# A change to a kernel

A Trainium2 kernel in raw Bass. Each change is traced through the code before it is run; then its result is given, and at the end why.

## The inputs

From the reference program:

~~~python
D_MODEL = 1024
BATCH = 1
SEQ = 2048
DEPTH = 1
DEC_BATCH = 8
DEC_SEQ = 16
PAST_LEN = 512
CHUNK = 64
QBLOCK = 128
N_HEADS = 8
QK_NOPE = 64
QK_ROPE = 32
V_DIM = 64
Q_LORA = 256
KV_LORA = 256
ROPE_THETA = 10000.0
MLA_WIDTH = N_HEADS * V_DIM
ATTN_SCALE = 1.0 / math.sqrt(QK_NOPE + QK_ROPE)
POOL_WINDOWS = (2, 4, 8, 16)
N_POOL_GROUPS = 4
POOL_WIDTH = D_MODEL - MLA_WIDTH
POOL_GROUP_W = POOL_WIDTH // N_POOL_GROUPS
POOL_HIST = max(POOL_WINDOWS) - 1
IN_WIDTH = Q_LORA + KV_LORA + QK_ROPE + POOL_WIDTH
D_FF = 2816
CONV_W = 3
PLE_DIM = 256
ALPHA = (2 * DEPTH) ** 0.25
BETA = (8 * DEPTH) ** -0.25
LN_EPS = 1e-5
RMS_EPS = 1e-6
NEG = -1e30
kernel_name = "mla_pool_convffn_deepnorm_stream_step"
_drawn_inputs = setup_inputs
def setup_inputs(seed: int = 0) -> dict:
    key = jax.random.key(seed)
    ks = jax.random.split(key, 32)
    f32 = jnp.float32
    nrm = lambda k, shape, std: jax.random.normal(k, shape, f32) * std
    return {
        "x_prompt": nrm(ks[0], (BATCH, SEQ, D_MODEL), 1.0),
        "x_sample": nrm(ks[1], (DEC_BATCH, DEC_SEQ, D_MODEL), 1.0),
        "cache_ckv": nrm(ks[2], (DEPTH, DEC_BATCH, PAST_LEN, KV_LORA), 1.0),
        "cache_krope": nrm(ks[3], (DEPTH, DEC_BATCH, PAST_LEN, QK_ROPE), 1.0),
        "state_pool": nrm(ks[4], (DEPTH, DEC_BATCH, POOL_HIST, POOL_WIDTH), 1.0),
        "state_ffn_conv": nrm(ks[5], (DEPTH, DEC_BATCH, CONV_W - 1, 2 * D_FF), 1.0),
        "p_prompt": nrm(ks[6], (DEPTH, BATCH, SEQ, PLE_DIM), 1.0),
        "p_sample": nrm(ks[7], (DEPTH, DEC_BATCH, DEC_SEQ, PLE_DIM), 1.0),
        "w_in": nrm(ks[8], (DEPTH, D_MODEL, IN_WIDTH), D_MODEL ** -0.5),
        "g_q": 1.0 + nrm(ks[9], (DEPTH, Q_LORA), 0.02),
        "w_q_b": nrm(ks[10], (DEPTH, Q_LORA, N_HEADS * (QK_NOPE + QK_ROPE)), Q_LORA ** -0.5),
        "g_kv": 1.0 + nrm(ks[11], (DEPTH, KV_LORA), 0.02),
        "w_kv_b": nrm(ks[12], (DEPTH, KV_LORA, N_HEADS * (QK_NOPE + V_DIM)), KV_LORA ** -0.5),
        "w_pool": nrm(ks[13], (DEPTH, N_POOL_GROUPS, POOL_GROUP_W, POOL_GROUP_W), POOL_GROUP_W ** -0.5),
        "s_pool": 1.0 + nrm(ks[14], (DEPTH, POOL_WIDTH), 0.02),
        "w_o": nrm(ks[15], (DEPTH, D_MODEL, D_MODEL), BETA * D_MODEL ** -0.5),
        "ln1_g": 1.0 + nrm(ks[16], (DEPTH, D_MODEL), 0.02),
        "ln1_b": nrm(ks[17], (DEPTH, D_MODEL), 0.02),
        "w_up": nrm(ks[18], (DEPTH, D_MODEL, 2 * D_FF), D_MODEL ** -0.5),
        "w_dw": nrm(ks[19], (DEPTH, CONV_W, 2 * D_FF), CONV_W ** -0.5),
        "b_dw": nrm(ks[20], (DEPTH, 2 * D_FF), 0.02),
        "w_down": nrm(ks[21], (DEPTH, D_FF, D_MODEL), BETA * D_FF ** -0.5),
        "w_pg": nrm(ks[22], (DEPTH, D_MODEL, D_MODEL), D_MODEL ** -0.5),
        "w_pe": nrm(ks[23], (DEPTH, PLE_DIM, D_MODEL), BETA * PLE_DIM ** -0.5),
        "ln2_g": 1.0 + nrm(ks[24], (DEPTH, D_MODEL), 0.02),
        "ln2_b": nrm(ks[25], (DEPTH, D_MODEL), 0.02),
    }
def setup_inputs(seed=0):
    import zlib
    import numpy as np
    out = dict(_drawn_inputs(seed))
    spreads = {}
    factors = {'cache_krope': 4.322,
     'g_q': 8.0,
     'g_kv': 2.817,
     's_pool': 8.0,
     'ln1_g': 2.822,
     'ln1_b': 2.811,
     'b_dw': 7.138,
     'ln2_g': 2.847,
     'ln2_b': 2.806}
    for name, (base, spread) in spreads.items():
        noise = np.random.default_rng([zlib.crc32(name.encode()), seed]).standard_normal(out[name].shape)
        drawn = base * np.exp(spread * noise) if base else spread * noise
        out[name] = __import__('jax').numpy.asarray(drawn.astype(out[name].dtype))
    for name, factor in factors.items():
        out[name] = (out[name] * factor).astype(out[name].dtype)
    return out
~~~

## The kernel

This version passes the check below. Parts that the changes do not touch are left out, as marked.

~~~python
from contextlib import ExitStack
import concourse.bass as bass
from concourse import mybir
F32 = mybir.dt.float32
F32R = mybir.dt.float32r
ACT = mybir.ActivationFunctionType
ALU = mybir.AluOpType
AX = mybir.AxisListType
P = 128
D = 1024
KD = D // P
SEQ = 2048
ROWS, NEW, PAST = 8, 16, 512
SAMPLE = ROWS * NEW
TOK = SEQ + SAMPLE
# ... lines 16 to 32 left out
class Arena:
    def __init__(self, nc, ctx, tag):
        self.nc, self.ctx, self.tag = nc, ctx, tag
    def sb(self, name, shape, dt=F32):
        return self.ctx.enter_context(self.nc.sbuf_tensor(f"{self.tag}_{name}", shape, dt))
    def bank(self, name):
        return self.ctx.enter_context(self.nc.psum_tensor(f"{self.tag}_{name}", [P, 512], F32))
    def sem(self, name):
        return self.nc.alloc_semaphore(name=f"{self.tag}_{name}")
def take(eng, met):
    eng.sem_inc(met, 1)
def f32(ap):
    return ap.bitcast(F32)
# ... lines 46 to 71 left out
def project(nc, g, hand, x_pair):
    with ExitStack() as ctx:
        ar = Arena(nc, ctx, "pj")
        sb, bank, sem = ar.sb, ar.bank, ar.sem
# ... lines 76 to 184 left out
        def _(sp):
# ... lines 186 to 195 left out
            def load_x(c, width=CW):
                for k in range(KD):
                    sp.wait_ge(split_lo, x_piece(c, k) - RAW + 1)
                    sp.dma_start(x_from(c, k), g["x_t"][k * P:(k + 1) * P, ds(c * CW, width)])\
                      .then_inc(landed[x_slot(k)], 16)
# ... lines 201 to 548 left out
def heads(nc, g, hand, x_pair):
    assert KEYS // 64 == PAST // 64
    with ExitStack() as ctx:
        ar, ars = Arena(nc, ctx, "hd"), Arena(nc, ctx, "sa")
        sb, sem = ar.sb, ar.sem
# ... lines 554 to 595 left out
        xhi, xlo, first_in = sem("xhi"), sem("xlo"), sem("first_in")
# ... lines 597 to 777 left out
        def _(act):
# ... lines 779 to 787 left out
            def copy(i):
                _, n = UNITS_H[i]
                act.wait_ge(done, i + 1)
                rows, by = (NOPE, SCALE) if n < 8 else (P, 1.0)
                if sample(i):
                    dst = q_s[0:NOPE, n, :]
                else:
                    dst = out[0:rows, ring(i), :]
                    if fills(i):
                        act.wait_ge(stored[ring(i)], 16 * fills(i))
                act.activation(dst, ps[i % H_BANKS][0:rows, 0:width(i)], ACT.Copy, scale=by).then_inc(copied, 1)
# ... lines 799 to 1133 left out
        self.odd = [odd[:, i, :] for i in range(4)]
# ... lines 1135 to 1157 left out
def phase_attend(nc, g):
    with ExitStack() as ctx:
        hand = Handover(nc, ctx)
# ... lines 1161 to 1168 left out
        odd = ar.sb("odd", [P, 4, SEQ], F32R)
# ... lines 1170 to 1176 left out
def attend(nc, g, pre):
    with ExitStack() as ctx:
        ar = Arena(nc, ctx, "at")
        sb, bank, sem = ar.sb, ar.bank, ar.sem
# ... lines 1181 to 1351 left out
        def _(act):
# ... lines 1353 to 1376 left out
            def opening(c):
# ... lines 1378 to 1498 left out
        def _(pe):
# ... lines 1500 to 1521 left out
            def turn(s):
# ... lines 1523 to 1559 left out
            def values(i):
# ... lines 1561 to 1564 left out
                if kt == 0:
                    pe.wait_ge(split_lo, piece(h, PIECES.index(("v", 0))))
# ... lines 1567 to 1598 left out
    pass
TT = TOK // P
# ... lines 1601 to 1607 stand in the diff
        ar = Arena(nc, ctx, "mx")
        sb, bank, sem = ar.sb, ar.bank, ar.sem
# ... lines 1610 to 1631 left out
        sig, prod, summed = sem("sig"), sem("prod"), sem("summed")
        powered = sem("powered")
        st_x, st_y = sem("st_x"), sem("st_y")
        W = pre.pieces + [(rest_hi[:, n, :], rest_lo[:, n, :]) for n in range(7)] + [pre.final]
# ... lines 1636 to 1642 stand in the diff
        idle_m = [m_raw[:, u].rearrange("p k t -> p (k t)") for u in range(2)]
        ahead_raw = {"A11": idle_m[0][:, H[0]], "A12": idle_m[0][:, H[1]], "S1": idle_m[1][:, H[0]],
# ... lines 1645 to 1652 stand in the diff
        slot = [pre.slot(n) for n in range(len(W))]
        def wait_piece(eng, n):
# ... lines 1655 to 1659 left out
        def _(sp):
            sp.sem_inc(st_x, 48)
            sp.sem_inc(st_y, 16)
# ... lines 1663 to 1675 left out
            def load_x(t, u):
                sp.dma_start(x_raw[:, u, :], g["x"][ds(t * P, P), :]).then_inc(x_in[u], 16)
# ... lines 1678 to 1689 left out
            def store_y(t):
                sp.wait_ge(summed, at(t, 1, 0))
                sp.dma_start(g["y0"][ds(t * P, P), :], gate).then_inc(st_y, 16)
# ... lines 1693 to 1746 left out
        def _(pool):
# ... lines 1748 to 1799 left out
            pool.wait_ge(ahead_in["A11"], 16)
            pool.wait_ge(ahead_in["S1"], 16)
            pool.wait_ge(resid, at(TT - 2, 2, 1))
            pool.tensor_tensor(a["S3"], a["A11"], a["S1"], ALU.subtract).then_inc(ahead_sum, 1)
            pool.wait_ge(ahead_sum, 1)
            pool.wait_ge(ahead_in["A22"], 16)
            pool.tensor_tensor(a["S1"], a["S1"], a["A22"], ALU.add).then_inc(ahead_sum, 1)
            pool.wait_ge(ahead_sum, 2)
            pool.tensor_tensor(a["S2"], a["S1"], a["A11"], ALU.subtract).then_inc(ahead_sum, 1)
            form(TT - 2)
            normalise(TT - 1, 0)
            pool.wait_ge(ahead_in["A12"], 16)
            pool.wait_ge(ahead_sum, 3)
            pool.tensor_tensor(a["S4"], a["A12"], a["S2"], ALU.subtract).then_inc(ahead_sum, 1)
            for name in AHEAD_POOL:
                pool.wait_ge(ahead_hi, AHEAD_HIGHS.index(name) + 1)
# ... lines 1816 to 1821 stand in the diff
                act.sem_inc(s, 2 * n)
            def weight(n):
# ... lines 1824 to 1834 left out
            def split_ahead(name):
                if name in AHEAD_SUMS:
                    act.wait_ge(ahead_sum, AHEAD_SUMS.index(name) + 1)
                else:
                    act.wait_ge(ahead_in[name], 16)
                act.wait_ge(mixed, at(TT - 1, 1, 0))
                act.activation(ahead[name][0], ahead_raw[name], ACT.Copy).then_inc(ahead_hi, 1)
# ... lines 1842 to 1878 left out
        def _(dve):
# ... lines 1880 to 1886 left out
            def residual(t, u, fill):
# ... lines 1888 to 1890 left out
                for i in range(2):
                    dve.scalar_tensor_tensor(work[:, u, H[i]], x_raw[:, u, H[i]], ALPHA, ps_m[i][:, :], ALU.mult,
                                             ALU.add).then_inc(resid, 1)
            def statistics(t, u):
# ... lines 1895 to 1901 left out
                dve.tensor_scalar(var_eps[:, u:u + 1], mv[:, u, 1:2], LN_EPS, None, ALU.add).then_inc(eps, 1)
# ... lines 1903 to 1906 left out
            def shift(t, u):
                dve.wait_ge(scaled, at(t, 1, 0))
                dve.tensor_tensor(work[:, u, :], work[:, u, :], ln_b, ALU.add).then_inc(shifted, 1)
# ... lines 1910 to 1916 left out
            def output(t, u):
                for i in range(2):
# ... lines 1919 to 1921 left out
                    dve.tensor_tensor(gate[:, H[i]], gate[:, H[i]], ps_e[i][:, :], ALU.mult).then_inc(prod, 1)
                dve.wait_ge(prod, at(t, 2, 1))
                dve.scalar_tensor_tensor(gate, work[:, u, :], ALPHA, gate, ALU.mult, ALU.add).then_inc(summed, 1)
# ... lines 1925 to 1940 left out
            with dve.Fori(0, 8) as it:
# ... lines 1942 to 1948 stand in the diff
            output(TT - 1, 0)
        @block.tensor
        def _(pe):
            for s, n in ((mixed, 1), (emb, 1), (turned, 2), (gated, 1)):
                pe.sem_inc(s, 2 * n)
# ... lines 1954 to 1967 left out
            def embed(t, u, first=False):
# ... lines 1969 to 1971 left out
                pe.wait_ge(prod, at(t - 1, 2, 1))
# ... lines 1973 to 1977 left out
            def turn(t, u):
# ... lines 1979 to 2018 left out
BLOCKS = (6, 6, 5)
FIRST = (0, 6, 12)
# ... lines 2021 to 2023 left out
PRODUCTS = 7
A11, A12, S2, S1, S3, S4, A22 = range(PRODUCTS)
B11, B21, T2, T1, T3, B22, T4 = range(PRODUCTS)
# ... lines 2027 to 2029 left out
PAIRS_F = FT // 2
LAST = PAIRS_F - 1
# ... lines 2032 to 2041 left out
def token_slot(hand, odd, j):
    if j in (B11, B21):
        return tuple(flat(t)[:, j * XW:(j + 1) * XW] for t in (hand.hi, hand.lo))
    at0 = (0 if j == T2 else 2) * XW
    return flat(odd)[:, at0:at0 + XW], flat(odd)[:, at0 + XW:at0 + 2 * XW]
def operand_rows(g, b, j):
    name, c, width = {B11: ("q_t", 0, 3), B21: ("q_t", 1, 3), B22: ("q_t", 2, 3),
                      T2: ("x1_t", 0, 4), T1: ("x1_t", 1, 4), T3: ("x1_t", 2, 4), T4: ("x1_t", 3, 4)}[j]
    rows = g[name].rearrange("a t -> (a t)").rearrange("(n p c) -> p n c", p=P, c=width * TILE_X)
    return rows[:, FIRST[b]:FIRST[b] + BLOCKS[b], c * TILE_X:(c + 1) * TILE_X]
# ... lines 2052 to 2059 stand in the diff
        ar = Arena(nc, ctx, "ff")
        sb, bank, sem = ar.sb, ar.bank, ar.sem
        w = [weight_slot(w_first, hand, j) for j in range(PRODUCTS)]
        w_raw = sb("w_raw", [P, PRODUCTS + 1, CW])
        x_own = sb("x_own", [P, 6, XW], F32R)
        x_sets = [token_slot(hand, odd, j) for j in (B11, B21, T2, T1)] \
            + [(x_own[:, 2 * n, :], x_own[:, 2 * n + 1, :]) for n in range(3)]
        d_own = sb("d_own", [P, 2, CW], F32R)
        last_odd = odd[:, 3, :]
# ... lines 2069 to 2090 left out
        raw_in = {j: sem(f"raw_in{j}") for j in (A11, A12, S1)}
        sums_in = {j: sem(f"sums_in{j}") for j in SUMS}
# ... lines 2093 to 2099 stand in the diff
        xhi, xlo_dve, xlo_pool = sem("xhi"), sem("xlo_dve"), sem("xlo_pool")
        prod, copied, joined = sem("prod"), sem("copied"), sem("joined")
# ... lines 2102 to 2110 left out
        H = (slice(0, 512), slice(512, 1024))
        def per_f(b, f, per, k):
            return (b * FT + f + 2) * per + k + 1
# ... lines 2114 to 2182 left out
        def _(sp):
            def load_up(b, f, pf, par, at_f, roles):
                for j in roles:
                    nb, nf = following(b, f, -2 if j == A22 else -1)
                    sp.wait_ge(*low_done(nb, nf, j))
                    if nb == 0 and b == 0:
                        take(sp, met)
                        sp.wait_ge(combined, sum_n(nb, nf, {A22: 1, A12: 3}.get(j, 2)))
                        if j == S1 and not (isinstance(f, int) and f == 1):
                            take(sp, met)
                            sp.wait_ge(sums_out[S1], 16 * (f - 1))
# ... lines 2194 to 2206 left out
            def store_sums(f, roles):
                for j in roles:
                    sp.wait_ge(combined, sum_n(0, f, SUMS.index(j)))
                    if not isinstance(f, int):
                        take(sp, met)
                    sp.dma_start(kept(f, j), w_raw[:, j, :]).then_inc(sums_out[j], 16)
            def load_sums(b, f, roles):
                for j in roles:
                    nb, nf = following(b, f, -1)
                    sp.wait_ge(*low_done(nb, nf, j))
# ... lines 2217 to 2223 left out
            def load_down(b, p, at_d, m):
                if m > 0:
                    sp.wait_ge(dlo, down_n(b, p, m - 1))
                elif isinstance(p, int) and p == 0:
                    sp.wait_ge(dlo, down_n(b - 1, LAST, 3))
                else:
                    sp.wait_ge(dlo, down_n(b, p - 1, 3))
                take(sp, met)
                sp.dma_start(d_raw[:, :], piece(at_d, m // 2, CW * (m % 2), CW)).then_inc(d_in, 16)
            def load_x(b, j):
                if b > 0:
                    sp.wait_ge(prod, per_f(b - 1, FT - 1, PRODUCTS, j))
                dst = f32(x_sets[j][1][:, 0:BLOCKS[b] * TILE_X]).rearrange("p (n c) -> p n c", c=TILE_X)
# ... lines 2237 to 2247 stand in the diff
                        here = hist[:, :, 2 * i + s, :]
                        if out:
                            there = g["conv_s"].rearrange("p (s q i) r t -> p s q i (r t)", s=2, i=2)[:, s, :, i, :]
                            sp.dma_start(there, here).then_inc(st_c, 16)
# ... lines 2252 to 2254 left out
            def next_loads(b, f, p, par, at_next, roles):
                nb, nf = following(b, f, 2)
                if nb == 3:
                    return
                for j in roles:
                    if j in SUMS and nb > 0:
# ... lines 2261 to 2294 stand in the diff
            for b in range(3):
                even_loads(b, 0, 0, 2, (-1, 12))
                if b == 0:
                    sp.dma_start(ln_g[:, :], g["ln2_g"]).then_inc(ln_in, 16)
                    sp.dma_start(ln_b[:, :], g["ln2_b"]).then_inc(ln_in, 16)
# ... lines 2300 to 2313 stand in the diff
                odd_loads(b, FT - 1, LAST, 1, (9, 10))
            sp.wait_ge(carried, per_f(2, FT - 1, 2, 1))
            sp.dma_start(g["conv_p"].rearrange("p (s f) t -> p s f t", s=2), carry[:, :, :, :]).then_inc(st_c, 16)
# ... lines 2317 to 2328 stand in the diff
                if j in POOL_W[b]:
                    pool.wait_ge(whi, split_n(b, f, j))
                    pool.tensor_tensor(w[j][1], w_raw[:, j, :], f32(w[j][0]), ALU.subtract).then_inc(wlo_pool, 1)
            def combine(b, f, pf, par, ops=range(4)):
                pb, pf_ = following(b, f, -1)
                def stored(j):
                    if not (isinstance(f, int) and f == 1):
                        pool.wait_ge(sums_out[j], 16 * (f - 1))
                a11, a12, s1, a22 = w_raw[:, A11, :], w_raw[:, A12, :], w_raw[:, S1, :], raw22(par)
                s2, s3, s4 = w_raw[:, S2, :], w_raw[:, S3, :], w_raw[:, S4, :]
                if 0 in ops:
                    pool.wait_ge(combined, sum_n(pb, pf_, 3))
                    pool.wait_ge(raw_in[A11], 16 * (b * FT + f + 1))
                    pool.wait_ge(raw_in[S1], 16 * (b * FT + f + 1))
                    pool.wait_ge(*low_done(pb, pf_, S3))
                    stored(S3)
                    pool.tensor_tensor(s3, a11, s1, ALU.subtract).then_inc(combined, 1)
                    pool.wait_ge(combined, sum_n(b, f, 0))
                    pool.wait_ge(raw_in22[par], 16 * (b * PAIRS_F + pf + 1))
                    pool.tensor_tensor(s1, s1, a22, ALU.add).then_inc(combined, 1)
                    pool.wait_ge(combined, sum_n(b, f, 1))
                    pool.wait_ge(*low_done(pb, pf_, S2))
                    stored(S2)
                    pool.tensor_tensor(s2, s1, a11, ALU.subtract).then_inc(combined, 1)
                if 3 in ops:
                    pool.wait_ge(combined, sum_n(b, f, 2))
                    pool.wait_ge(raw_in[A12], 16 * (b * FT + f + 1))
                    pool.wait_ge(*low_done(pb, pf_, S4))
                    stored(S4)
                    pool.tensor_tensor(s4, a12, s2, ALU.subtract).then_inc(combined, 1)
# ... lines 2359 to 2363 left out
            def tokens(b, roles):
                w_ = BLOCKS[b] * TILE_X
                for j in roles:
                    hi, lo = (t[:, 0:w_] for t in x_sets[j])
                    pool.wait_ge(xhi, PRODUCTS * b + j + 1)
                    pool.tensor_tensor(lo, f32(lo), f32(hi), ALU.subtract).then_inc(xlo_pool, 1)
# ... lines 2370 to 2378 left out
            def scale(b, tiles):
                for t in tiles:
                    pool.wait_ge(centred, FIRST[b] + t + 1)
                    pool.tensor_tensor(y[t], y[t], ln_g[:, :], ALU.mult).then_inc(scaled, 1)
# ... lines 2383 to 2391 stand in the diff
                    if not (isinstance(f, int) and f == FT - 2):
                        combine(0, f + 2, p + 1, 0, (3,))
                else:
                    if not (isinstance(f, int) and f == 0):
                        down_lows(b, p - 1, (3,))
                    weight_low(b, f + 1, S3)
                    if not at_end(b, p):
                        down_lows(b, p, (0,))
                    weight_low(b, f + 1, S4)
            def odd(b, f, p):
                nb, nf = following(b, f, 1)
                down_lows(b, p, (0, 1, 2) if at_end(b, p) else (1, 2))
# ... lines 2404 to 2412 stand in the diff
                if b > 0:
                    down_lows(b - 1, LAST, (3,))
                    tokens(b, POOL_X)
# ... lines 2416 to 2429 left out
            down_lows(2, LAST, (3,))
# ... lines 2431 to 2436 left out
        def _(act):
            for s, n in ((copied, 4), (carried, 2)):
# ... lines 2439 to 2445 stand in the diff
                    if j == A22:
                        act.wait_ge(raw_in22[par], 16 * (b * PAIRS_F + pf + 1))
                        raw = raw22(par)
                    elif j in (A11, A12):
                        act.wait_ge(raw_in[j], 16 * (b * FT + f + 1))
                    elif b == 0:
                        act.wait_ge(combined, sum_n(b, f, SUMS.index(j)))
                    else:
                        act.wait_ge(sums_in[j], 16 * ((b - 1) * FT + f + 1))
                    nb, nf = following(b, f, -1)
                    act.wait_ge(prod, per_f(nb, nf, PRODUCTS, j))
                    act.activation(w[j][0], raw, ACT.Copy).then_inc(whi, 1)
            def down_highs(b, p, parts):
                for m in parts:
                    act.wait_ge(d_in, 16 * (down_n(b, p, m) - 4))
                    if at_end(b, p):
                        act.wait_ge(prod, per_f(2, FT - 1, PRODUCTS, A12 if m < 2 else S2))
# ... lines 2463 to 2465 left out
            def tokens(b, roles):
                w_ = BLOCKS[b] * TILE_X
                for j in roles:
                    act.wait_ge(x_in[j], 16 * (b + 1))
                    hi, lo = (t[:, 0:w_] for t in x_sets[j])
                    act.activation(hi, f32(lo), ACT.Copy).then_inc(xhi, 1)
            def copy(b, f, par, k):
                s, right, j = ((0, 0, A11), (0, 1, S2), (1, 1, S3), (1, 0, A22))[k]
                pb, pf = following(b, f, -1)
                if k == 0:
                    act.wait_ge(joined, per_f(pb, pf, 4, 0))
                else:
                    act.wait_ge(conv, per_f(pb, pf, 4, 1 if s == 0 else 3))
                act.wait_ge(prod, per_f(b, f, PRODUCTS, j))
                if k == 0:
                    act.activation(first[:, 0:HALVES[b]], ps_x[par][:, 0:HALVES[b]], ACT.Copy).then_inc(copied, 1)
                    return
                for dst, src, _ in halves_of(b, s, right, ps_x[par]):
                    op = act.activation(dst, src, ACT.Copy)
                op.then_inc(copied, 1)
            def carry_in(b, f, p, i, s):
                pb, pf = following(b, f, -1)
                at_f = slice(f, f + 1) if isinstance(f, int) else ds(f, 1)
                act.wait_ge(conv, per_f(pb, pf, 4, 1 if s == 0 else 3))
                act.wait_ge(carried, per_f(pb, pf, 2, s))
# ... lines 2491 to 2500 left out
            def begin(b, f, p, i, s):
# ... lines 2502 to 2504 left out
                act.wait_ge(joined, per_f(b, f, 4, 3))
                if s == 1:
                    act.wait_ge(copied, per_f(b, f, 4, 3))
                nb, nf = following(b, f, -1)
                if s == 0:
                    act.wait_ge(hlo, done_n(nb, nf))
                else:
                    act.wait_ge(mul, done_n(nb, nf))
# ... lines 2513 to 2518 left out
            def finish_up(b, f, p, i, par):
                nb, nf = following(b, f, 1)
# ... lines 2521 to 2527 left out
            def activate(b, f, p, i):
                act.wait_ge(conv, per_f(b, f, 4, 1))
                a = cv[0][:, 0:BLOCKS[b] * P]
                act.activation(a, a, ACT.Silu).then_inc(silu, 1)
            def product_hi(b, f, p, i):
                act.wait_ge(mul, done_n(b, f))
                if at_end(b, p):
                    act.wait_ge(prod, per_f(2, FT - 1, PRODUCTS, A11))
# ... lines 2536 to 2538 left out
            def centre(b, tiles):
                for t in tiles:
                    act.wait_ge(offs, FIRST[b] + t + 1)
                    act.activation(y[t], y[t], ACT.Identity, scale=rstd[:, t:t + 1],
                                   bias=offset[:, t:t + 1]).then_inc(centred, 1)
# ... lines 2544 to 2562 stand in the diff
                if before is not None:
# ... lines 2564 to 2592 stand in the diff
                act.wait_ge(const_in, 16)
                period(b, 1, 0, 1, (b, 0, 0, 0, 0), centring=((4,), (5,)) if b else None)
                period(b, 2, 1, 0, (b, 1, 0, 1, 1))
                period(b, 3, 1, 1, (b, 2, 1, 0, 0))
                with act.Fori(0, LAST - 2) as q:
                    period(b, 2 * q + 4, q + 2, 0, (b, 2 * q + 3, q + 1, 1, 1))
                    period(b, 2 * q + 5, q + 2, 1, (b, 2 * q + 4, q + 2, 0, 0))
                period(b, FT - 2, LAST, 0, (b, FT - 3, LAST - 1, 1, 1))
                period(b, FT - 1, LAST, 1, (b, FT - 2, LAST, 0, 0), x_next=b < 2)
            finish_up(2, FT - 1, LAST, 1, 1)
            down_highs(2, LAST, (3,))
            activate(2, FT - 1, LAST, 1)
            product_hi(2, FT - 1, LAST, 1)
            centre(2, range(BLOCKS[2]))
        @block.vector
        def _(dve):
            for s, n in ((conv, 4), (joined, 4)):
# ... lines 2610 to 2616 stand in the diff
            def weights(b, f, roles, par=None):
                for j in roles:
                    if j in POOL_W[b]:
                        continue
                    raw = raw22(par) if j == A22 else w_raw[:, j, :]
                    dve.wait_ge(whi, split_n(b, f, j))
                    dve.tensor_tensor(w[j][1], raw, f32(w[j][0]), ALU.subtract).then_inc(wlo_dve, 1)
            def tokens(b, roles):
                w_ = BLOCKS[b] * TILE_X
                for j in roles:
                    hi, lo = (t[:, 0:w_] for t in x_sets[j])
                    dve.wait_ge(xhi, PRODUCTS * b + j + 1)
                    dve.tensor_tensor(lo, f32(lo), f32(hi), ALU.subtract).then_inc(xlo_dve, 1)
            def join(b, f, par, k):
                s, right, bank, j, c = ((0, 0, ps_z, A12, 0), (0, 1, ps_y, S1, 1), (1, 1, ps_y, S3, 2),
                                        (0, 1, ps_z, S4, 2))[k]
                dve.wait_ge(prod, per_f(b, f, PRODUCTS, j))
                dve.wait_ge(copied, per_f(b, f, 4, c))
                if k == 3:
                    dve.wait_ge(joined, per_f(b, f, 4, 1))
                if k == 0:
                    pb, pf = following(b, f, -1)
                    dve.wait_ge(conv, per_f(pb, pf, 4, 1))
# ... lines 2640 to 2642 left out
            def convolve(b, f, p, i, s):
# ... lines 2644 to 2647 left out
                for k in (1, 0):
                    if k == 0:
                        dve.wait_ge(conv, per_f(b, f, 4, 2 * s))
# ... lines 2651 to 2657 left out
            def gate(b, f, p, i):
                z, v = (t[:, 0:BLOCKS[b] * P] for t in cv)
                dve.wait_ge(silu, b * FT + f + 1)
                dve.wait_ge(conv, per_f(b, f, 4, 3))
# ... lines 2662 to 2666 left out
            def add(b, p, t):
                dve.wait_ge(down, per_pair(b, p, 1, t))
                if t == 0:
                    dve.wait_ge(added, per_pair(b, p - 1, 2, 2 * BLOCKS[b] - 1))
                for i in range(2):
                    dve.tensor_tensor(y[t][:, H[i]], y[t][:, H[i]], ps_d[2 * (t % 2) + i][:, :], ALU.add)\
                       .then_inc(added, 1)
            def statistics(b, t):
                n = FIRST[b] + t + 1
                dve.wait_ge(added, per_pair(b, LAST, 2, 2 * t + 1))
# ... lines 2677 to 2682 left out
                dve.tensor_scalar(var_eps[:, t:t + 1], mv[:, t, 1:2], LN_EPS, None, ALU.add).then_inc(eps, 1)
            def shift(b, t):
                dve.wait_ge(scaled, FIRST[b] + t + 1)
                dve.tensor_tensor(y[t], y[t], ln_b[:, :], ALU.add).then_inc(shifted, 1)
            def period(b, f, par, before, adds=None, x_next=False, after_last=False, shifts=((), (), (), ())):
# ... lines 2688 to 2690 left out
                nb, nf = following(b, f, 1)
                more = nb < 3
                if before is not None:
                    convolve(*before, 0)
# ... lines 2695 to 2700 stand in the diff
                join(b, f, par, 0)
                if before is not None:
                    hidden_low(*before)
                shift_tiles(1)
# ... lines 2705 to 2740 stand in the diff
                dve.wait_ge(const_in, 16)
                period(b, 1, 1, (b, 0, 0, 0), shifts=((), (), (0, 1), (2, 3)) if b else none)
                period(b, 2, 0, (b, 1, 0, 1), adds=(b, 0), shifts=((4,), (5,), (), ()) if b else none)
                period(b, 3, 1, (b, 2, 1, 0))
                with dve.Fori(0, LAST - 2) as q:
                    period(b, 2 * q + 4, 0, (b, 2 * q + 3, q + 1, 1), adds=(b, q + 1))
                    period(b, 2 * q + 5, 1, (b, 2 * q + 4, q + 2, 0))
                period(b, FT - 2, 0, (b, FT - 3, LAST - 1, 1), adds=(b, LAST - 1) if b < 2 else None)
                period(b, FT - 1, 1, (b, FT - 2, LAST, 0), x_next=b < 2)
# ... lines 2750 to 2764 left out
        def _(pe):
            pe.sem_inc(prod, 2 * PRODUCTS)
            pe.sem_inc(down, BLOCKS[0])
            def multiply(b, f, par, roles, opening=False):
                hw = HALVES[b]
                pb, pf = following(b, f, -1)
# ... lines 2771 to 2780 stand in the diff
                    elif j == A12:
                        pe.wait_ge(joined, per_f(pb, pf, 4, 3))
                    elif j == S2:
                        pe.wait_ge(copied, per_f(b, f, 4, 0))
                    elif j == S1:
                        pe.wait_ge(joined, per_f(pb, pf, 4, 2))
                    elif j == S3:
                        pe.wait_ge(copied, per_f(b, f, 4, 1))
                    elif j == S4:
                        pe.wait_ge(joined, per_f(b, f, 4, 0))
                    else:
                        pe.wait_ge(copied, per_f(b, f, 4, 2))
                    bank = {A12: ps_z, S4: ps_z, S1: ps_y}.get(j, ps_x[par])[:, 0:hw]\
                        .rearrange("p (t c) -> p t c", c=HT)
                    w_hi, w_lo = w[j]
                    x_hi, x_lo = (t[:, 0:BLOCKS[b] * TILE_X].rearrange("p (t k c) -> p t k c", k=HALF_K, c=HT)
                                  for t in x_sets[j])
                    for k in range(HALF_K):
                        cols = slice(k * P, (k + 1) * P)
                        mm = product(pe, bank, (w_hi[:, cols], w_lo[:, cols]), (x_hi[:, :, k, :], x_lo[:, :, k, :]),
                                     k == 0 and j in (A11, A12, S1, S4), k == HALF_K - 1, skip_group_check=True)
                    mm.then_inc(prod, 1)
            def downs(b, p):
# ... lines 2804 to 2806 left out
                for t in range(BLOCKS[b]):
# ... lines 2808 to 2814 left out
                            mm = product(pe, ps_d[2 * (t % 2) + i][:, :], (h[s][0][:, cols], h[s][1][:, cols]),
                                         d[2 * s + i], s == 0, s == 1)
# ... lines 2817 to 2826 stand in the diff
                    downs(b, q)
                    multiply(b, 2 * q + 2, 0, after_downs)
                    multiply(b, 2 * q + 3, 1, range(PRODUCTS))
                multiply(b, FT - 2, 0, before_downs)
                if b < 2:
                    downs(b, LAST - 1)
                multiply(b, FT - 2, 0, after_downs)
                multiply(b, FT - 1, 1, range(PRODUCTS))
# ... lines 2835 to 2929 left out
~~~

## The check

Each version is built for the chip and then run in the instruction-level simulator with its race detector on. The run must end, and the outputs must be finite and agree with the reference within bounds. A version can fail by a data race, a semaphore race, a deadlock, NaN or inf, wrong values, a read of memory that it has not written, or a refusal by the build. The simulator fills memory that was never written with NaN and refuses most reads of bytes that still belong to an earlier tile.

## Change 1, to the kernel above

~~~diff
--- before.py
+++ after.py
@@ -1601,7 +1601,7 @@
 LN_EPS = 1e-5
 AHEAD_W = ("A11", "A12", "S2", "S1", "S3", "S4", "A22")
 AHEAD_SUMS = ("S3", "S1", "S2", "S4")
-AHEAD_HIGHS = ("A11", "A12", "A22", "S3", "S1", "S2", "B11", "B21", "S4")
+AHEAD_HIGHS = ("A11", "A12", "A22", "S3", "S1", "S2", "B11", "B21", "S4", "T2", "T1")
 AHEAD_POOL = ("S3", "S1", "S2")
 def mix(nc, g, pre, hand, odd, x_in_ffn):
     with ExitStack() as ctx:
@@ -1636,7 +1636,7 @@
         W_O, W_E, W_G = W[0:KD], W[KD:KD + 2], W[KD + 2:]
         H = (slice(0, 512), slice(512, 1024))
         ahead_in = {name: sem(f"ahead_in_{name}") for name in ("A11", "A12", "S1", "A22")}
-        ahead_in |= {"B11": x_in_ffn[B11], "B21": x_in_ffn[B21]}
+        ahead_in |= {"B11": x_in_ffn[B11], "B21": x_in_ffn[B21], "T2": x_in_ffn[T2], "T1": x_in_ffn[T1]}
         ahead_hi, ahead_sum = sem("ahead_hi"), sem("ahead_sum")
         ahead_pool, ahead_dve = sem("ahead_pool"), sem("ahead_dve")
         formed, ahead_out = sem("formed"), sem("ahead_out")
@@ -1645,8 +1645,8 @@
                      "A22": idle_m[1][:, H[1]], "S3": x_raw[:, 1, H[0]], "S2": x_raw[:, 1, H[1]],
                      "S4": x_raw[:, 0, H[0]]}
         ahead = {name: weight_slot(pre.w_first, hand, j) for j, name in enumerate(AHEAD_W)}
-        ahead |= {"B11": token_slot(hand, odd, B11), "B21": token_slot(hand, odd, B21)}
-        ahead_raw |= {name: f32(ahead[name][1]) for name in ("B11", "B21")}
+        ahead |= {name: token_slot(hand, odd, j) for name, j in (("B11", B11), ("B21", B21), ("T2", T2), ("T1", T1))}
+        ahead_raw |= {name: f32(ahead[name][1]) for name in ("B11", "B21", "T2", "T1")}
         quarters = x1_t.rearrange("p (h s k c) -> p h s k c", h=2, s=2, c=HT)
         def m_pair(t):
             return (pre.m1_hi, pre.m1_lo) if isinstance(t, int) and t == 1 else (m_hi[:, :, :], m_lo[:, :, :])
@@ -1816,6 +1816,9 @@
                 pool.tensor_tensor(ahead[name][1], ahead_raw[name], f32(ahead[name][0]), ALU.subtract)\
                     .then_inc(ahead_pool, 1)
             form(TT - 1)
+            pool.wait_ge(ahead_hi, AHEAD_HIGHS.index("T1") + 1)
+            pool.tensor_tensor(ahead["T1"][1], ahead_raw["T1"], f32(ahead["T1"][0]), ALU.subtract)\
+                .then_inc(ahead_pool, 1)
         @block.scalar
         def _(act):
             for s, n in ((thi, 2), (tcopy, 2), (sig, 2)):
@@ -1942,7 +1945,7 @@
                 step(2 * it, 0, it + 1)
                 step(2 * it + 1, 1, it + 2)
             lows(TT - 1)
-            for name in ("A11", "A12", "A22", "B11", "B21", "S4"):
+            for name in ("A11", "A12", "A22", "B11", "B21", "S4", "T2"):
                 dve.wait_ge(ahead_hi, AHEAD_HIGHS.index(name) + 1)
                 dve.tensor_tensor(ahead[name][1], ahead_raw[name], f32(ahead[name][0]), ALU.subtract)\
                    .then_inc(ahead_dve, 1)
@@ -2052,8 +2055,8 @@
 SUMS = (S3, S1, S2, S4)
 POOL_W = ((), (S3, S4), (S3, S4))
 DVE_W = tuple(tuple(j for j in range(PRODUCTS) if j not in POOL_W[b]) for b in range(3))
-POOL_X = (T1, T3, T4)
-DVE_X = (T2, B22)
+POOL_X = (T1, T4)
+DVE_X = (B11, B21, T2, T3, B22)
 def ffn(nc, g, hand, w_first, odd, x_in):
     assert sum(BLOCKS) == TT
     with ExitStack() as ctx:
@@ -2093,7 +2096,7 @@
         sums_out = {j: sem(f"sums_out{j}") for j in SUMS}
         raw_in22 = [sem("raw_in22_0"), sem("raw_in22_1")]
         d_in = sem("d_in")
-        y_in, st_y, st_c = sem("y_in"), sem("st_y"), sem("st_c")
+        y_in, st_y, st_c = sem("y_in"), [sem(f"st_y{t}") for t in range(BLOCKS[0])], sem("st_c")
         combined, whi = sem("combined"), sem("whi")
         wlo_dve, wlo_pool = sem("wlo_dve"), sem("wlo_pool")
         dhi, dlo = sem("dhi"), sem("dlo")
@@ -2237,11 +2240,13 @@
                 sp.dma_start(dst, operand_rows(g, b, j)).then_inc(x_in[j], 16)
             def load_y(b, t):
                 r = (FIRST[b] + t) * P
+                if b > 0:
+                    sp.wait_ge(st_y[t], 16 * b)
                 sp.dma_start(y[t], g["y0"][r:r + P, :]).then_inc(y_in, 16)
             def store_y(b, t):
                 r = (FIRST[b] + t) * P
                 sp.wait_ge(shifted, FIRST[b] + t + 1)
-                sp.dma_start(g["y"][r:r + P, :], y[t]).then_inc(st_y, 16)
+                sp.dma_start(g["y"][r:r + P, :], y[t]).then_inc(st_y[t], 16)
             def hist_dmas(out):
                 for s in range(2):
                     for i in range(2):
@@ -2261,34 +2266,47 @@
                         load_sums(nb, nf, (j,))
                     elif j not in (S2, S3, S4):
                         load_up(nb, nf, p + 1 if nb == b else 0, par, at_next, (j,))
-            def even_loads(b, f, p, at_next, at_d):
+            def even_loads(b, f, p, at_next, at_d, turning=False):
+                next_loads(b, f, p, 0, at_next, () if b == 0 else (A11, A22))
+                load_down(b, p, at_d, 0)
+                if turning:
+                    for t in (2, 3):
+                        load_y(b, t)
                 if b == 0:
                     store_sums(f + 1, (S3, S1, S2))
-                next_loads(b, f, p, 0, at_next, (A11, A22))
-                load_down(b, p, at_d, 0)
-                if b == 0:
+                    next_loads(b, f, p, 0, at_next, (A11, A22))
                     store_sums(f + 1, (S4,))
-                next_loads(b, f, p, 0, at_next, (S2, A12, S1, S3))
+                next_loads(b, f, p, 0, at_next, (A12,))
+                if turning:
+                    for t in range(4, BLOCKS[b - 1]):
+                        store_y(b - 1, t)
+                    for t in range(4, BLOCKS[b]):
+                        load_y(b, t)
+                next_loads(b, f, p, 0, at_next, (S2, S1, S3))
                 load_down(b, p, at_d, 1)
                 next_loads(b, f, p, 0, at_next, (S4,))
-            def odd_loads(b, f, p, at_next, at_d):
+            def odd_loads(b, f, p, at_next, at_d, turning=False):
                 turn = isinstance(f, int) and f == FT - 1
                 load_down(b, p, at_d, 2)
-                if b == 0 and not turn:
-                    store_sums(f + 1, (S3, S1, S2))
                 for j in range(PRODUCTS):
                     if turn and b < 2:
                         load_x(b + 1, j)
-                    next_loads(b, f, p, 1, at_next, ((A11, A22), (A12,), (S2,), (S1,), (S3,), (S4,), ())[j])
-                    if j == 0 and b == 0 and not turn:
-                        store_sums(f + 1, (S4,))
+                    next_loads(b, f, p, 1, at_next, ((A11, A22), (A12,), (), (), (S2, S1), (S3,), (S4,))[j])
+                    if j == 1 and b == 0 and not turn:
+                        store_sums(f + 1, SUMS)
                     if j == 1:
                         load_down(b, p, at_d, 3)
+                    if turning and j in (4, 5):
+                        for t in (2 * j - 8, 2 * j - 7):
+                            store_y(b - 1, t)
+                if turning:
+                    for t in (0, 1):
+                        load_y(b, t)
             for j in (A11, A12, S1):
                 sp.sem_inc(raw_in[j], 16)
             sp.sem_inc(raw_in22[0], 16)
+            load_x(0, T3)
             load_up(0, 1, 0, 1, 1, (A11, S1, A22, A12))
-            load_x(0, T3)
             load_x(0, B22)
             load_x(0, T4)
             sp.dma_start(taps[:, :, :, :], g["taps"]).then_inc(const_in, 16)
@@ -2300,14 +2318,11 @@
                     hist_dmas(False)
                     for t in range(BLOCKS[0]):
                         load_y(0, t)
-                odd_loads(b, 1, 0, 3, (-1, 12))
+                odd_loads(b, 1, 0, 3, (-1, 12), turning=b > 0)
                 if b > 0:
-                    for t in range(BLOCKS[b - 1]):
-                        store_y(b - 1, t)
-                    sp.wait_ge(st_y, 16 * FIRST[b])
-                    for t in range(BLOCKS[b]):
-                        load_y(b, t)
-                with sp.Fori(0, LAST - 1) as q:
+                    even_loads(b, 2, 1, 4, (0, 12), turning=True)
+                    odd_loads(b, 3, 1, 5, (0, 12))
+                with sp.Fori(0 if b == 0 else 1, LAST - 1) as q:
                     even_loads(b, 2 * q + 2, q + 1, (q, 10), (q, 12))
                     odd_loads(b, 2 * q + 3, q + 1, (q, 14), (q, 12))
                 even_loads(b, FT - 2, LAST, 0, (9, 10))
@@ -2317,12 +2332,14 @@
             hist_dmas(True)
             for t in range(BLOCKS[2]):
                 store_y(2, t)
-            sp.wait_ge(st_y, 16 * TT)
+            for t in range(BLOCKS[0]):
+                sp.wait_ge(st_y[t], 16 * (3 if t < BLOCKS[2] else 2))
             sp.wait_ge(st_c, 16 * 5)
         @block.gpsimd
         def _(pool):
             pool.sem_inc(combined, 3 * 4)
             pool.sem_inc(dlo, 4)
+            pool.sem_inc(xlo_pool, 1)
             pool.memset(power[:, :], -0.5).then_inc(powered, 1)
             pool.wait_ge(powered, 1)
             def weight_low(b, f, j):
@@ -2383,9 +2400,9 @@
             def even(b, f, p):
                 if b == 0:
                     if not (isinstance(f, int) and f == 0):
-                        combine(0, f + 1, p, 1, (0, 1, 2))
                         down_lows(0, p - 1, (3,))
-                        combine(0, f + 1, p, 1, (3,))
+                        pool.wait_ge(prod, per_f(0, f, PRODUCTS, S1))
+                        combine(0, f + 1, p, 1)
                     if not (isinstance(f, int) and f == FT - 2):
                         combine(0, f + 2, p + 1, 0, (0, 1, 2))
                     down_lows(0, p, (0,))
@@ -2404,9 +2421,8 @@
                 if nb < 3:
                     weight_low(nb, nf, S3)
                     weight_low(nb, nf, S4)
-            tokens(0, POOL_X[0:1])
             combine(0, 1, 0, 1)
-            tokens(0, POOL_X[1:])
+            tokens(0, (T4,))
             even(0, 0, 0)
             odd(0, 1, 0)
             for b in range(3):
@@ -2439,7 +2455,7 @@
                 act.sem_inc(s, 2 * n)
             act.sem_inc(whi, 2 * PRODUCTS)
             act.sem_inc(dhi, 4)
-            act.sem_inc(xhi, 2)
+            act.sem_inc(xhi, 4)
             def weights(b, f, roles, pf=None, par=None):
                 for j in roles:
                     raw = w_raw[:, j, :]
@@ -2544,19 +2560,20 @@
             def period(b, f, p, i, before, x_next=False, centring=None):
                 nb, nf = following(b, f, 1)
                 more = nb < 3
+                begins = isinstance(f, int) and f == 0
                 if before is not None:
                     finish_up(*before)
+                copy(b, f, i, 0)
                 carry_in(b, f, p, i, 0)
                 if before is not None:
                     weights(b, f, (A22,), p, i)
                     activate(*before[:4])
-                copy(b, f, i, 0)
+                if begins:
+                    tokens(b, (T1,) if b else (T3,))
                 if i == 1:
                     down_highs(b, p, (0, 1) if at_end(b, p) else (1,))
                 elif before is not None:
                     down_highs(before[0], before[2], (3,))
-                if b == 0 and isinstance(f, int) and f == 0:
-                    tokens(0, (T1,))
                 if more:
                     weights(nb, nf, (A11,))
                 carry_in(b, f, p, i, 1)
@@ -2564,29 +2581,28 @@
                     product_hi(*before[:4])
                 if more:
                     weights(nb, nf, (A12,))
-                if i == 0 and isinstance(f, int) and f == 0:
-                    tokens(b, (T2, T1, T3, B22, T4) if b else (T3, B22, T4))
+                if begins:
+                    tokens(b, (T3, B22, T4) if b else (B22, T4))
                 copy(b, f, i, 1)
-                if more:
-                    weights(nb, nf, (S2,))
+                if x_next:
+                    tokens(b + 1, (B11,))
                 if centring is not None:
                     centre(b - 1, centring[0])
                 if i == 1:
                     down_highs(b, p, (2,))
+                copy(b, f, i, 2)
                 if more:
-                    weights(nb, nf, (S1,))
+                    weights(nb, nf, (S2,))
+                if x_next:
+                    tokens(b + 1, (B21,))
+                if more:
+                    weights(nb, nf, (S1, S3))
+                if x_next:
+                    tokens(b + 1, (T2,))
                 if centring is not None:
                     centre(b - 1, centring[1])
-                if x_next:
-                    tokens(b + 1, (B11,))
-                copy(b, f, i, 2)
-                if more:
-                    weights(nb, nf, (S3,))
-                if x_next:
-                    tokens(b + 1, (B21,))
                 if i == 0 and not at_end(b, p):
                     down_highs(b, p, (0,))
-            tokens(0, (T2,))
             act.wait_ge(cleared, 1)
             for b in range(3):
                 period(b, 0, 0, 0, (b - 1, FT - 1, LAST, 1, 1) if b else None, centring=((0, 1), (2, 3)) if b else None)
@@ -2610,7 +2626,7 @@
                 dve.sem_inc(s, 2 * n)
             dve.sem_inc(added, 2 * BLOCKS[0])
             dve.sem_inc(wlo_dve, 2 * PRODUCTS)
-            dve.sem_inc(xlo_dve, 2)
+            dve.sem_inc(xlo_dve, 3)
             dve.sem_inc(hlo, 1)
             dve.sem_inc(mul, 1)
             dve.memset(carry[:, :, :, :], 0.0).then_inc(cleared, 1)
@@ -2695,6 +2711,8 @@
                     convolve(*before, 1)
                     gate(*before)
                     weights(b, f, (S4, A22), par)
+                if b == 0 and isinstance(f, int) and f == 0:
+                    tokens(0, (T3,))
                 if more:
                     weights(nb, nf, (A11,))
                 shift_tiles(0)
@@ -2705,36 +2723,41 @@
                 if more:
                     weights(nb, nf, (A12,))
                 if after_last:
+                    tokens(b, (T3,))
                     for t in range(BLOCKS[b - 1]):
                         add(b - 1, LAST, t)
                         statistics(b - 1, t)
                         if t == 1:
-                            tokens(b, (T2,))
-                        if t == 3:
                             tokens(b, (B22,))
                 if b == 0 and isinstance(f, int) and f == 0:
                     tokens(0, (B22,))
-                if more:
-                    weights(nb, nf, (S2,))
                 join(b, f, par, 1)
-                if more:
-                    weights(nb, nf, (S1,))
                 if x_next:
                     tokens(b + 1, (B11,))
                 join(b, f, par, 2)
                 shift_tiles(2)
                 if more:
+                    weights(nb, nf, (S2,))
+                if par == 0:
+                    if adds is not None and isinstance(adds[1], int) and adds[1] == 0:
+                        dve.wait_ge(y_in, 16 * (FIRST[b] + BLOCKS[b]))
+                    if adds is not None:
+                        add(*adds, 0)
+                    weights(nb, nf, (S1,))
+                    if adds is not None:
+                        add(*adds, 1)
                     weights(nb, nf, (S3,))
+                    if adds is not None:
+                        for t in range(2, BLOCKS[b]):
+                            add(*adds, t)
                 if x_next:
                     tokens(b + 1, (B21,))
-                if adds is not None:
-                    if isinstance(adds[1], int) and adds[1] == 0:
-                        dve.wait_ge(y_in, 16 * (FIRST[b] + BLOCKS[b]))
-                    for t in range(BLOCKS[b]):
-                        add(*adds, t)
                 join(b, f, par, 3)
+                if more and par == 1:
+                    weights(nb, nf, (S1, S3))
+                if x_next:
+                    tokens(b + 1, (T2,))
                 shift_tiles(3)
-            tokens(0, (T2,))
             for b in range(3):
                 none = ((), (), (), ())
                 period(b, 0, 0, (b - 1, FT - 1, LAST, 1) if b else None, after_last=b > 0)
@@ -2771,10 +2794,10 @@
                 qb, qf = following(b, f, -2)
                 for j in roles:
                     if opening:
-                        if j in (T1, T3, T4):
-                            pe.wait_ge(xlo_pool, 3 * b + (T1, T3, T4).index(j) + 1)
+                        if j in POOL_X:
+                            pe.wait_ge(xlo_pool, len(POOL_X) * b + POOL_X.index(j) + 1)
                         else:
-                            pe.wait_ge(xlo_dve, 4 * b + (B11, B21, T2, B22).index(j) + 1)
+                            pe.wait_ge(xlo_dve, len(DVE_X) * b + DVE_X.index(j) + 1)
                     pe.wait_ge(*low_done(b, f, j))
                     if j == A11:
                         pe.wait_ge(copied, per_f(qb, qf, 4, 3))
@@ -2817,10 +2840,10 @@
                     mm.then_inc(down, 1)
             before_downs, after_downs = (A11, A12, S2, S1, S3), (S4, A22)
             for b in range(3):
-                multiply(b, 0, 0, (A11, A12), opening=True)
+                multiply(b, 0, 0, (A11, A12, S2), opening=True)
                 if b > 0:
                     downs(b - 1, LAST)
-                multiply(b, 0, 0, (S2, S1, S3, S4, A22), opening=True)
+                multiply(b, 0, 0, (S1, S3, S4, A22), opening=True)
                 multiply(b, 1, 1, range(PRODUCTS))
                 with pe.Fori(0, LAST - 1) as q:
                     multiply(b, 2 * q + 2, 0, before_downs)
~~~

### Trace

1. Hunks in order.
 - Mix: `AHEAD_HIGHS` gains T2, T1; `ahead_in`, `ahead`, `ahead_raw` gain their `x_in_ffn` semaphores and `odd` slots. Pool forms the T1 low, DVE the T2 low.
 - Feed-forward setup: `POOL_X`=(T1,T4), `DVE_X`=(B11,B21,T2,T3,B22); `st_y` becomes six semaphores.
 - SP: `load_y`/`store_y` use `st_y[t]`; `even_loads`/`odd_loads` are reordered, with tile stores and loads folded in when `turning`. For b>0, pair 1 is peeled out of the Fori.
 - Pool: one `xlo_pool` pre-increment, `even` reordered, `tokens(0,(T4,))`.
 - ACT: `xhi` starts at 4; copy 0 and copy 2 move earlier, token splits move.
 - DVE: `xlo_dve` starts at 3; S1/S3 lows and adds interleave.
 - PE: opening waits use the new lists; S2 moves before `downs`.

2. Slots of the moved splits. XW is 6·TILE_X; with TILE_X=256, XW=1536. T2 takes `odd` columns 0–3071 and T1 3072–6143, exactly three rows of 2048, clear of `last_odd`. The raw data is the low half. The old first block split T2 and T1 without any `load_x(0, T2)` or `load_x(0, T1)` in the printed feed-forward start, so those loads were issued earlier; `act.wait_ge(ahead_in[name], 16)` now takes their semaphores before the first read. The operands are SBUF tensors, legal for ACT, Pool and DVE.

3. Are the mix counts right? T2 is entry 10 and T1 entry 11 of `AHEAD_HIGHS`; DVE waits 10, Pool waits 11 after `form(TT - 1)`. The ACT loop issuing these splits is left out; if it iterates `AHEAD_HIGHS`, both increments come. What else might occupy the high halves of `odd` late in mix is also unprinted.

4. `xhi` order. The index is 7b+j+1 with B11..T4 as 0..6. Block 0 starts at 4; ACT then gives T3 (5), B22 (6), T4 (7). For the next block, the last period gives B11, B21, T2 (8, 9, 10), and period 0 gives T1, T3, B22, T4 (11–14). The order matches.

5. Low counts. `xlo_dve` block 0: three pre-counted, then T3=4, B22=5, against PE waits 5·0+index+1. Block 1: B11, B21, T2 in the x_next period, then T3 and B22 under `after_last`: 6–10. `xlo_pool`: T1 pre-counted as 1, T4=2, then 3 and 4. No later producer can satisfy an earlier wait.

6. Opening, block 0: can it stall? PE runs A11, A12, then S2, which waits `copied` k=0. ACT's copy 0 is now first in period 0 and needs only A11's `prod`. ACT then splits T3, which SP loads first. DVE makes the T3 low; PE's S3 waits for it and for copy 1. ACT's copy 1 follows weights A12 and B22/T4, whose loads precede SP's loop. ACT's copy 2 waits on S3, which needs no later ACT work. This chain advances.

7. Copy 0 before carry-in: is a wait lost? It still follows `finish_up(*before)`, within which `begin` waits `joined` 3 of the earlier period, and it has its own `joined` 0 and `prod` waits. `activate` now trails A11 of the present f; PE's A11 does not need that activation. At odd f, A11 follows `downs(q)`, which uses the hidden product of an earlier period.

8. Block 0 sums, with f=2. Pool finishes low 3 of pair 0, waits S1 of f=2, then combines f=3. It needs raw A11 and S1 of 3 from `odd_loads(1)`; S1 there waits `sums_out[S1]` 32, and `store_sums(2, SUMS)` is issued at j=1, before S1 at j=4. SP even: load_down 0 (pair 0 low 3, done by Pool first), stores of 3, loads of A11/A22 of 4, store S4, A12, S1. Pool's combine of 4 needs those and DVE's S3 low of 3. That low sits after add 1, which needs `downs(0)`, whose low 3 Pool has already supplied. No cycle closes.

9. Does a load now overtake a reader? In odd periods A11, A22 and A12 precede the stores, but `load_up` keeps `combined` waits 2, 1 and 3 inside block 0. At FT-2 the next block's A11 loads still follow `store_sums` of S3, S1, S2, and A12 follows S4, which covers the raw readers.

10. DVE even half: S2 low, add 0, S1 low, add 1, S3 low, other adds, join 3. PE puts downs between S3 and S4, so adds before join 3 match PE order. In odd halves S1/S3 follow join 3; SP's S1 load at j=4 waits on that and nothing in join 3 waits on that load. The unguarded even-half `weights` is safe since f ≤ FT-2.

11. y tiles at b=1. `odd_loads(1,1)` stores 0,1 after shift 2 of period 1 and 2,3 after shift 3, then loads 0,1 on `st_y[t]` ≥ 16. `even_loads(1,2)` loads 2,3; after A12 it stores 4,5 and loads them. DVE shifts 4,5 in period 2 by `shift_tiles(1)`, before its `y_in` wait of 16·12. SP's earlier A12 load needs DVE's A12 low of 3, also before that wait, so there is no cycle. At b=2 five tiles reload at 32; final waits are 48 for t<5 and 32 for t=5, matching three and two stores. Each semaphore carries one tile's stores, and the `y_in` wait asks for the full total; the Trainium skill says only the full increment means DMA data landed.

12. Turn. SP loads T2 at j=2 after `prod` S2, and ACT writes its high after `x_in`, so PE is done with the old operand. S2 for (b,0) before `downs` needs the T2 low (end of the last period) and copy 0 (right after `finish_up`); neither needs those downs. Pool does low 3 before `tokens`, so the downs proceed, and DVE's T3 low precedes its adds.

13. Peeled trip: the Fori at q=0 gave f=2, pair 1, `(0,12)`, reproduced; it then starts at q=1. The next-load position is integer 4 or 5 instead of `(0,10)` or `(0,14)`. Earlier integers 0–3 fit the f number; the conversion is left out, so 4 and 5 cannot be confirmed.

14. Weighing: no printed line yields a race or stall. The riskiest new access is ACT writing T2/T1 highs into `odd` during mix, guarded by `act.wait_ge(mixed, at(TT - 1, 1, 0))` and the `ahead_in` wait. Residual doubt is the unprinted mix split loop and integer positions. The forecast is a pass.

Verdict before the run: it passes the check (chance of passing: 73 in 100).

### Result

The version passed the check. It also gave the right result on a Trainium2 chip.

## Why change 1 passed

A near version deadlocked:

~~~text
DeadlockException: Deadlock detected!
simulate(): machine quiescent with 31 timeline(s) still parked — deadlock:
  core 0 I-16030: parked on SemWait { wait: SyncWait { sync_type: semaphore, id: 219, ant_name: Some("ff_wlo_dve"), wait_mode: sem_ge_imm, wait_value: Some(180), wait_reg: None }, receive_overhead_ns: 0 }
  core 0 I-17027: parked on SemWait { wait: SyncWait { sync_type: semaphore, id: 221, ant_name: Some("ff_dhi"), wait_mode: sem_ge_reg, wait_value: None, wait_reg: Some("Pool_tmp_17024") }, receive_overhead_ns: 35 }
[cut]
~~~

From that version to this one:

~~~diff
--- before.py
+++ after.py
@@ -2277,5 +2277,5 @@
                     next_loads(b, f, p, 0, at_next, (A11, A22))
                     store_sums(f + 1, (S4,))
-                next_loads(b, f, p, 0, at_next, (A12, S2, S1, S3))
+                next_loads(b, f, p, 0, at_next, (A12,))
                 if turning:
                     for t in range(4, BLOCKS[b - 1]):
@@ -2283,4 +2283,5 @@
                     for t in range(4, BLOCKS[b]):
                         load_y(b, t)
+                next_loads(b, f, p, 0, at_next, (S2, S1, S3))
                 load_down(b, p, at_d, 1)
                 next_loads(b, f, p, 0, at_next, (S4,))
@@ -2320,6 +2321,6 @@
                 odd_loads(b, 1, 0, 3, (-1, 12), turning=b > 0)
                 if b > 0:
-                    even_loads(b, 2, 1, 4, 6, turning=True)
-                    odd_loads(b, 3, 1, (0, 14), 6)
+                    even_loads(b, 2, 1, 4, (0, 12), turning=True)
+                    odd_loads(b, 3, 1, 5, (0, 12))
                 with sp.Fori(0 if b == 0 else 1, LAST - 1) as q:
                     even_loads(b, 2 * q + 2, q + 1, (q, 10), (q, 12))
~~~

The easiest place to break is the turn to a new block, where SP stores and reloads the last y tiles among weight loads. In `period` at f=2, DVE runs `dve.wait_ge(y_in, 16 * (FIRST[b] + BLOCKS[b]))` before `add(*adds, 0)` and `weights(nb, nf, (S1,))`. So the S1 low of f=3 needs every `load_y` of the block first.

SP's S1 load for f=4 runs `sp.wait_ge(*low_done(nb, nf, j))` on that low. The near version issued `(A12, S2, S1, S3)` ahead of `load_y` for tiles 4 and 5: SP waited for DVE, DVE for SP's loads. The passing version issues only `(A12,)` first and puts `next_loads(b, f, p, 0, at_next, (S2, S1, S3))` after them.

The message fits exactly: with FT = 2816/128 = 22, `ff_wlo_dve` has 14 preset, 21·7 = 147 in block 0 and three times 5 in block 1, giving 176; A11, A12, S2, S1 of f=3 then make S1 number 180. The Pool timeline on `ff_dhi` is likely downstream, since DVE is held before `add(*adds, 0)`, which reads the banks that `downs` fills; the waits that tie `dhi` to `downs` are in left-out lines. The message does not show DVE's `y_in` wait. The rule, that a queue cannot pass its own wait, follows from the code and the message.

The trace in hindsight. The forecast was right. Step 11 decided it: it placed DVE's "`y_in` wait of 16·12" and found that the A12 load ahead of the y loads needs only an earlier low. It did not go on to say that S1, the next DVE low behind that wait, must have its load after them; that is the edge the near version closed. Step 3 (the mix split loop), step 7 (the body of `finish_up`), step 2 (TILE_X) and step 13 (integer positions) rested on left-out lines; the run settles the doubts of steps 3 and 13 as to passing.

To carry over. When tile reloads are moved among weight loads on one DMA issuing queue, list the wait of each load issued ahead of them and check that its producer does not itself sit behind a wait for those reloads, at the first turn of a block.
